# A change to a kernel

A Trainium2 kernel in raw Bass. Each change is traced through the code before it is run; then its result is given, and at the end why.

## The inputs

From the reference program:

~~~python
D_MODEL = 2048
BATCH = 1
SEQ = 256
DEPTH = 2
DEC_BATCH = 1
DEC_SEQ = 64
PAST_LEN = 256
CHUNK = 64
N_A = (DEPTH + 1) // 2
N_C = DEPTH // 2
EPS = 1e-6
RET_HEADS = 8
RET_DK = 128
RET_DV = 128
RET_WIDTH = RET_HEADS * RET_DV
POOL_WINDOWS = (2, 4, 8, 16)
POOL_GROUPS = 4
POOL_WIDTH = D_MODEL // 2
POOL_GROUP_DIM = POOL_WIDTH // POOL_GROUPS
POOL_BUF = max(POOL_WINDOWS) - 1
IN_A = 2 * RET_HEADS * RET_DK + 2 * RET_WIDTH + POOL_WIDTH
ML_HEADS = 8
ML_DK = 128
ML_DV = 256
ML_QK = ML_HEADS * ML_DK
ML_V = ML_HEADS * ML_DV
ML_CONV = 4
IN_C = 2 * ML_QK + 2 * ML_V + 2 * ML_HEADS
D_FF = 5632
FFN_CONV = 3
kernel_name = 'streaming_retention_pool_mlstm_convffn'
_drawn_inputs = setup_inputs
def setup_inputs(seed: int = 0) -> dict:
    key = jax.random.key(seed)
    ks = iter(jax.random.split(key, 40))
    nrm = lambda shape, scale: scale * jax.random.normal(next(ks), shape, jnp.float32)
    return {
        'x_prompt': nrm((BATCH, SEQ, D_MODEL), 1.0),
        'x_sample': nrm((DEC_BATCH, DEC_SEQ, D_MODEL), 1.0),
        'state_ret': nrm((N_A, DEC_BATCH, RET_HEADS, RET_DK, RET_DV), 0.3),
        'cache_pool': nrm((N_A, DEC_BATCH, POOL_BUF, POOL_WIDTH), 1.0),
        'state_mlstm_C': nrm((N_C, DEC_BATCH, ML_HEADS, ML_DK, ML_DV), 0.3),
        'state_mlstm_n': nrm((N_C, DEC_BATCH, ML_HEADS, ML_DK), 0.3),
        'state_mlstm_m': nrm((N_C, DEC_BATCH, ML_HEADS), 1.0),
        'cache_mlstm_conv': nrm((N_C, DEC_BATCH, ML_CONV - 1, 2 * ML_QK), 1.0),
        'cache_ffn_conv': nrm((DEPTH, DEC_BATCH, FFN_CONV - 1, D_FF), 1.0),
        'norm_mix': 1.0 + nrm((DEPTH, D_MODEL), 0.02),
        'norm_ffn': 1.0 + nrm((DEPTH, D_MODEL), 0.02),
        'norm_final': 1.0 + nrm((D_MODEL,), 0.02),
        'w_in_a': nrm((N_A, D_MODEL, IN_A), D_MODEL ** -0.5),
        'w_pool': nrm((N_A, POOL_GROUPS, POOL_GROUP_DIM, POOL_GROUP_DIM), POOL_GROUP_DIM ** -0.5),
        'pool_scale': 1.0 + nrm((N_A, POOL_WIDTH), 0.1),
        'w_out_a': nrm((N_A, RET_WIDTH + POOL_WIDTH, D_MODEL), (RET_WIDTH + POOL_WIDTH) ** -0.5),
        'w_in_c': nrm((N_C, D_MODEL, IN_C), D_MODEL ** -0.5),
        'conv_c_w': nrm((N_C, ML_CONV, 2 * ML_QK), 0.5),
        'conv_c_b': nrm((N_C, 2 * ML_QK), 0.01),
        'b_i': nrm((N_C, ML_HEADS), 0.1),
        'b_f': jnp.linspace(3.0, 6.0, ML_HEADS, dtype=jnp.float32)[None, :] + nrm((N_C, ML_HEADS), 0.1),
        'ml_norm': 1.0 + nrm((N_C, ML_V), 0.02),
        'w_out_c': nrm((N_C, ML_V, D_MODEL), ML_V ** -0.5),
        'w_up': nrm((DEPTH, D_MODEL, D_FF), D_MODEL ** -0.5),
        'w_gate': nrm((DEPTH, D_MODEL, D_FF), D_MODEL ** -0.5),
        'ffn_conv_w': nrm((DEPTH, FFN_CONV, D_FF), 0.6),
        'ffn_conv_b': nrm((DEPTH, D_FF), 0.01),
        'w_down': nrm((DEPTH, D_FF, D_MODEL), D_FF ** -0.5),
    }
def setup_inputs(seed=0):
    import zlib
    import numpy as np
    out = dict(_drawn_inputs(seed))
    spreads = {}
    factors = {'norm_final': 2.91, 'ml_norm': 7.11, 'ffn_conv_b': 7.157}
    for name, (base, spread) in spreads.items():
        noise = np.random.default_rng([zlib.crc32(name.encode()), seed]).standard_normal(out[name].shape)
        drawn = base * np.exp(spread * noise) if base else spread * noise
        out[name] = __import__('jax').numpy.asarray(drawn.astype(out[name].dtype))
    for name, factor in factors.items():
        out[name] = (out[name] * factor).astype(out[name].dtype)
    return out
~~~

## The kernel

This version passes the check below. Parts that the changes do not touch are left out, as marked.

~~~python
from contextlib import ExitStack, contextmanager
import numpy as np
import concourse.bass as bass
from concourse import mybir
F32 = mybir.dt.float32
F32R = mybir.dt.float32r
ALU = mybir.AluOpType
ACT = mybir.ActivationFunctionType
P = 128
D_MODEL, SEQ, DEC_SEQ, PAST_LEN = 2048, 256, 64, 256
T = SEQ + DEC_SEQ
HEADS, DK = 8, 128
# ... lines 13 to 16 left out
KT = D_MODEL // P
# ... lines 18 to 20 left out
UK, UM = 4, 2
UW = UK * UM * P
WIDE_LO = 512 - T
AHEAD = RING - 1
U_HEADS = 0
U_POOL = U_HEADS + HEADS * 8
U_OUTA = U_POOL + POOL_GROUPS * 4
U_FFN0 = U_OUTA + KT // UM * 4
FFN_UNITS = FT // UM * 8 + KT // UM * FT // UK
U_ML = U_FFN0 + FFN_UNITS
U_GATES = U_ML + 4
GATE_UNITS = 2
U_OUTC = U_ML + GATE_UNITS + HEADS * 12
U_FFN1 = U_OUTC + KT // UM * 4
UNITS = U_FFN1 + FFN_UNITS
# ... lines 36 to 38 left out
PR_FFN0 = PR_OUTA + KT // UM
FFN_PAIRS = FT + len(BLOCKS) * KT // UM
FFN_GROUPS = FFN_PAIRS // 2
OUT_GROUPS = KT // UM // 2
PR_ML = PR_FFN0 + FFN_PAIRS
PR_OUTC = PR_ML + HEADS * 3
PR_FFN1 = PR_OUTC + KT // UM
# ... lines 46 to 48 left out
        self.at, self.width = {}, 0
    def add(self, name, width):
        self.at[name] = (self.width, width)
# ... lines 52 to 66 left out
class Count:
    def __init__(self, sem):
        self.sem, self.base, self.n, self.i, self.per = sem, 0, 0, None, 0
    def inc(self, ins):
        ins.then_inc(self.sem, 1)
        self.n += 1
# ... lines 73 to 87 left out
class Unit:
    def __init__(self, first, i=None, per=0):
        assert per % RING == 0
        self.first, self.i, self.per = first, i, per
        self.slot = first % RING
    def plus(self, k):
        return Unit(self.first + k, self.i, self.per)
    def number(self, add=0):
        return self.first + add if self.i is None else self.i * self.per + (self.first + add)
    def turn(self, scale, add):
        known = self.first // RING * scale + add
        return known if self.i is None else self.i * (self.per // RING * scale) + known
    @property
    def exists(self):
        return self.first < UNITS
def trunk_kernel(nc, x_in, weights, w_pool_in, cols_in, consts_in, ret_tables_in, ret_state_in, ml_state_in,
                 y_out, ret_out, pool_out, c_out, m_out, conv_out, ffn_out, m_scratch):
    with ExitStack() as ctx:
# ... lines 106 to 115 left out
        rt = sb("rt", T)
        sq_sum, sq_one = sb("sq_sum", T), sb("sq_one", T)
        std = sb("std", T)
# ... lines 119 to 121 left out
        used = [0]
        HALF = T // 2
        def piece(width, restart=False):
            if restart:
                used[0] = 0
            at = used[0]
            used[0] += width
            assert used[0] <= WORK, used
# ... lines 130 to 135 left out
        heads_only = used[0]
        first_sq = work[:, heads_only + 6 * T:heads_only + 6 * T + 16 * T]
        q_t, k_pad = piece(T), piece(3 * P)
        k_blocks_at = used[0]
# ... lines 140 to 147 left out
        v_blocks_at = used[0]
# ... lines 149 to 181 left out
        low_both = piece(4 * T)
        low_gate, low_up = low_both[:, 0:2 * T], low_both[:, 2 * T:4 * T]
        left, left_t = piece(4 * P), piece(4 * P)
# ... lines 185 to 192 stand in the diff
            return work[:, at:at + 3 * P].rearrange("p (n s a) -> p n s a", n=3, s=4)
        k_blocks, v_blocks = token_blocks(k_blocks_at), token_blocks(v_blocks_at)
        def turned_block(turned, s, f):
# ... lines 196 to 198 left out
        def two(ap, width=T):
            return ap.rearrange("p (m t) -> p m t", m=2)
        def tile(ap, t):
            return ap[:, bass.ds(t * T, T)]
        def tiles(ap, t):
            return ap[:, bass.ds(t * T, 2 * T)]
# ... lines 205 to 208 left out
        def highs(ap, t):
            return two(ap[:, bass.ds(t * 2 * T, 4 * T)], 2 * T)[:, :, 0:T]
        def lows(ap, t):
            return two(ap[:, bass.ds(t * 2 * T, 4 * T)], 2 * T)[:, :, T:2 * T]
# ... lines 213 to 215 left out
        eps, eps4 = con[:, CON["eps"]:CON["eps"] + 1], con[:, CON["eps4"]:CON["eps4"] + 1]
        late = con[:, CON["late"]:CON["late"] + SEQ]
        def blocks(ap, width):
# ... lines 219 to 224 stand in the diff
            return gb[:, 2 * b:2 * b + 2, 0:T]
        def lows_of(b):
            return gb[:, 2 * b:2 * b + 2, T:T + WIDE_LO]
        left_bank = ab[:, 1, :].rearrange("p (u c) -> p u c", u=2)
        def both(ap):
            return ap.unsqueeze(1).to_broadcast([P, 2, T])
        def sems(text):
            return [sem(name) for name in text.split()]
# ... lines 233 to 235 left out
        zeros_ready, first_a_hi, first_w_hi, first_a, first_w = sems(
            "zeros_ready first_a_hi first_w_hi first_a first_w")
        mix_loaded, cols_loaded, con_loaded, w_pool_loaded, ret_table_loaded, ret_s0_loaded, c_loaded = sems(
            "mix_loaded cols_loaded con_loaded w_pool_loaded ret_table_loaded ret_s0_loaded c_loaded")
        ret_stored, c_stored, y_stored, rows_stored = sems("ret_stored c_stored y_stored rows_stored")
        hi_ready, lo_ready, unit_used, pair_taken = sems("hi_ready lo_ready unit_used pair_taken")
        a_hi_ready, a_ready, sq_done, pool_step = sems("a_hi_ready a_ready sq_done pool_step")
        norm_sum, norm_std, rt_ready = sems("norm_sum norm_std rt_ready")
        first_squares, first_sum, last_added, last_squares, z_ready, rt_half = sems(
            "first_squares first_sum last_added last_squares z_ready rt_half")
        dve_step, = sems("dve_step")
        qk_raw, qk_ready, ret_intra, v_tok_ready, ret_state, mix_ready = sems(
            "qk_raw qk_ready ret_intra v_tok_ready ret_state mix_ready")
        ret_scores, ret_summed, ret_sq_sum = sems("ret_scores ret_summed ret_sq_sum")
        v_turned, v_tok_act, k_turned, k_tok_ready, k_tok_act, gate_ready = sems(
            "v_turned v_tok_act k_turned k_tok_ready k_tok_act gate_ready")
        gate_tanh, ret_sq, ret_std, mix_hi = sems("gate_tanh ret_sq ret_std mix_hi")
        b_ready, = sems("b_ready")
        pooled_ready, pool_summed, pool_hi = sems("pooled_ready pool_summed pool_hi")
        conv_ready, up_ready, f_ready, gelu_ready, up_hi = sems("conv_ready up_ready f_ready gelu_ready up_hi")
        gates_dve, gates_act, gates_turned, gates_tok = sems(
            "gates_dve gates_act gates_turned gates_tok")
        rows_in_dram, m_loaded = sems("rows_in_dram m_loaded")
        qk_conv, qk_tanh_ready, qk_silu, late_ready, iw_ready, dw_ready, ml_intra, vm_tok_ready = sems(
            "qk_conv qk_tanh_ready qk_silu late_ready iw_ready dw_ready ml_intra vm_tok_ready")
        ml_scores, vm_turned, ml_summed, num_sq_ready, ml_state, ml_var, ml_std, ml_rs = sems(
# ... lines 262 to 268 stand in the diff
            out, f = [], 0
            for k in BLOCKS:
                down_unit, down_pair = unit0 + 4 * k, pair0 + k
                out.append((f, k, unit0, pair0, down_unit, down_pair))
                unit0, pair0, f = down_unit + KT // UM * (k // UK), down_pair + KT // UM, f + k
# ... lines 274 to 276 left out
        def _(sp):
            def load(u):
                if u.i is not None or u.first >= RING:
# ... lines 280 to 283 left out
            def loads(first, count):
                with sp.Fori(0, count // RING) as i:
                    for j in range(RING):
                        load(Unit(first + j, i, RING))
            def head_row(array, h):
                return array[bass.ds(h, 1)].rearrange("o p n -> p (o n)")
            def load_x(n, first, count):
                q = slice(first * T, (first + count) * T)
                sp.dma_start(x[:, q], x_in[:, q]).then_inc(x_loaded[n], 16)
            for k in range(UK):
                part = slice(k * UM * P, (k + 1) * UM * P)
# ... lines 295 to 322 left out
            first = U_HEADS + HEADS * 8 + 8
            loads(first, 8)
            sp.wait_ge(ret_state, HEADS)
            sp.dma_start(ret_out[HEADS - 1], s_new).then_inc(ret_stored, 16)
            loads(first + 8, U_FFN0 + 32 - first - 8)
# ... lines 328 to 333 left out
            def load_m(h):
                sp.dma_start(m_b, m_scratch[bass.ds(h, 1)].to_broadcast([P, TP])).then_inc(m_loaded, 16)
# ... lines 336 to 354 left out
            sp.wait_ge(ml_state, HEADS)
            sp.dma_start(c_out[HEADS - 1], c_new).then_inc(c_stored, 16)
            sp.dma_start(conv_out, conv_rows).then_inc(rows_stored, 16)
            sp.dma_start(m_out, g_m[0:HEADS, 0:2]).then_inc(rows_stored, 16)
# ... lines 359 to 374 stand in the diff
            def add_square(t, sem_, at):
                pool.wait_ge(pool_step, step.value())
                pool.wait_ge(sem_, at)
                pool.wait_ge(cols_loaded, 16)
                step.inc(nc.gpsimd.tensor_tensor(sq_one[:], tile(x, t), tile(x, t), ALU.mult))
                pool.wait_ge(pool_step, step.value())
                step.inc(nc.gpsimd.tensor_tensor(sq_sum[:], sq_sum[:], sq_one[:], ALU.add))
            def squares(norm, pair, pairs=KT // 2):
                if norm > 1:
                    pool.wait_ge(norm_sum, norm)
                step.inc(nc.gpsimd.memset(sq_sum[:], 0.0))
# ... lines 386 to 389 left out
                nc.gpsimd.tensor_copy(sq_one[:, 0:1], sq_sum[:, 0:1]).then_inc(sq_done, 1)
            squares(1, PR_OUTA)
            squares(2, PR_ML - KT // 2)
# ... lines 393 to 402 stand in the diff
                pe.wait_ge(lo_ready, u.number(1))
                if kg == 0 and taken is not None:
                    pe.wait_ge(pair_taken, taken)
                for m in range(outs):
                    for k in range(UK):
                        at = u.slot * UW + (k * outs + m) * P
                        hi, lo = high(act, kg * UK + k), low(act, kg * UK + k)
                        for n, (w, v) in enumerate(((w_hi, hi), (w_hi, lo), (w_lo, hi))):
                            last = nc.tensor.matmul(bank(b, m), w[:, at:at + P], v,
                                                    start=kg == k == n == 0,
                                                    stop=kg == groups - 1 and k == UK - 1 and n == 2)
                last.then_inc(unit_used, 1)
            def left_of(u, q, quads, act, out):
                for k in range(UK):
                    t = (q * UK + k) * 2 * T + T + WIDE_LO
# ... lines 418 to 421 left out
            def wide_quad(u, q, quads, act, taken, group, apart=False, fresh=None, out=left_bank):
# ... lines 423 to 429 left out
                def next_left():
                    if final:
                        return
                    if fresh is not None:
                        pe.wait_ge(fresh[0], fresh[1] + fresh[2] * (q + 2))
                    pe.wait_ge(hi_ready, u.number(4))
# ... lines 436 to 442 stand in the diff
                        for k in range(UK):
                            at, t = u.plus(p).slot * UW + (k * UM + m) * P, (q * UK + k) * 2 * T
                            last = nc.tensor.matmul(gb[:, 2 * p + m, :], w_hi[:, at:at + P], act[:, t:t + 512],
# ... lines 446 to 464 stand in the diff
                        low_weights(p)
                late = fresh is not None and q == quads - 2
                high_weights(0)
                if not late:
                    next_left()
                high_weights(1)
                if late:
                    next_left()
                if not low_first:
                    for p in range(2):
                        low_weights(p)
# ... lines 476 to 530 left out
            def warm_up():
                pe.wait_ge(zeros_ready, 1)
                for n in range(3):
                    small(ab[:, 1, 0:T], std[:, 0:P], std[:])
            def first_unit():
                for k in range(UK):
# ... lines 537 to 544 left out
                    for m in range(UM):
                        at, hi, lo = (k * UM + m) * P, high(a, k), low(a, k)
                        for n, (w, v) in enumerate(((w_hi, hi), (w_hi, lo), (w_lo, hi))):
                            last = nc.tensor.matmul(bank(0, m), w[:, at:at + P], v,
                                                    start=k == n == 0, stop=False)
                last.then_inc(unit_used, 1)
# ... lines 551 to 590 left out
            def ffn(unit0, pair0, k_norm, a_base, f_base, group, last=False):
                for n, (f, k, u0, p0, down_u, down_p) in enumerate(ffn_blocks(unit0, pair0)):
# ... lines 593 to 619 left out
            def gate_unit(g):
                u = Unit(U_GATES + g)
                pe.wait_ge(lo_ready, u.number(1))
                for k in range(2 * UK):
                    at, kk = u.slot * UW + k * P, g * 2 * UK + k
                    for n, v in enumerate((high(a, kk), low(a, kk))):
# ... lines 626 to 628 left out
                last.then_inc(unit_used, 1)
# ... lines 630 to 634 left out
            def ml_scores_of(h):
# ... lines 636 to 638 left out
                for n, at in enumerate((0, P, s)):
# ... lines 640 to 726 left out
        def _(act):
            def split(u):
# ... lines 729 to 731 left out
                if u.i is not None or u.first >= RING:
                    act.wait_ge(unit_used, u.number(1 - RING))
                at = u.slot * UW
                nc.scalar.activation(w_hi[:, at:at + UW], raw[:, at:at + UW], ACT.Copy).then_inc(hi_ready, 1)
            def a_upper(p, weight, sem_, at):
                act.wait_ge(sem_, at)
                act.wait_ge(mix_loaded if weight == "mix0" else cols_loaded, 16)
                for m in range(2):
                    last = nc.scalar.activation(high(a, p * 2 + m), tile(x, p * 2 + m), ACT.Copy,
                                                scale=col(weight, p * 2, m))
                last.then_inc(a_hi_ready, 1)
            def norm(k):
                act.wait_ge(norm_sum, k + 1)
                nc.scalar.activation(std[:], ab[:, 0, 0:T], ACT.Sqrt, scale=1.0 / D_MODEL, bias=eps)\
# ... lines 746 to 749 left out
            def ret_place_v(h):
                act.wait_ge(v_turned, h + 1)
                for s in (0, 2):
                    for f in range(4):
                        last = nc.scalar.activation(token_rows(v_tok, s, f), turned_block(v_blocks, s, f), ACT.Copy)
                last.then_inc(v_tok_act, 1)
            def ret_place_k(h):
                act.wait_ge(k_turned, h + 1)
                for s in (0, 2):
                    for f in range(4):
                        last = nc.scalar.activation(token_rows(k_tok, s, f), turned_block(k_blocks, s, f), ACT.Copy)
                last.then_inc(k_tok_act, 1)
            def ret_squares(h):
                act.wait_ge(ret_summed, h + 1)
                nc.scalar.activation(mix, ab[:, 3, 0:T], ACT.Copy)
# ... lines 765 to 769 left out
            def ret_mix(h):
                act.wait_ge(mix_ready, h + 1)
                act.wait_ge(cols_loaded, 16)
                nc.scalar.activation(high(b, h), mix, ACT.Copy).then_inc(mix_hi, 1)
# ... lines 774 to 783 left out
            def pool_upper(j):
                act.wait_ge(pool_summed, j + 1)
                for m in range(2):
                    last = nc.scalar.activation(high(b, HEADS + 2 * j + m), ab[:, 2 + m, 0:T], ACT.Copy,
                                                scale=col("pool_scale", 0, 2 * (POOL_GROUPS - 1 - j) + m))
                last.then_inc(pool_hi, 1)
            def first_part(k):
                act.wait_ge(x_loaded[min(k, 2)], 16)
                nc.scalar.activation(high(a, k), tile(x, k), ACT.Copy, scale=col("mix0", k))\
                    .then_inc(a_hi_ready if k % 2 else first_a_hi, 1)
                at = slice(k * UM * P, (k + 1) * UM * P)
                act.wait_ge(first_raw[k] if k < UK - 1 else raw_loaded[0], 16)
                nc.scalar.activation(w_hi[:, at], raw[:, at], ACT.Copy)\
                    .then_inc(first_w_hi if k < UK - 1 else hi_ready, 1)
            act.dma_start(cols[:, 0:KT], cols_in[:, 0:KT]).then_inc(mix_loaded, 16)
            for n, (first, count) in enumerate(((0, 1), (1, 1), (2, 2))):
                at = slice(first * T, (first + count) * T)
# ... lines 801 to 844 left out
            def place_left(group, half):
                act.wait_ge(left_turned, group + 1)
                if half == 0:
                    act.wait_ge(left_added, group)
                for tokens in (2 * half, 2 * half + 1):
                    for feats in range(4):
                        last = nc.scalar.activation(left_t_blocks[feats * 32:(feats + 1) * 32, :, tokens, :],
                                                    left_blocks[tokens * 32:(tokens + 1) * 32, :, feats, :], ACT.Copy)
                last.then_inc(left_placed, 1)
            def out_groups(unit0, pair0, weight, extra, group):
# ... lines 855 to 867 left out
                a_upper(KT // UM - 2, weight, pair_taken, pair0 + KT // UM - 1)
# ... lines 869 to 872 left out
            def ffn_gelu(g):
                act.wait_ge(conv_ready, g + 1)
                nc.scalar.activation(g_act, g_conv, ACT.Gelu_apprx_tanh).then_inc(gelu_ready, 1)
            def ffn_upper(g, t):
                act.wait_ge(up_ready, g + 1)
                act.wait_ge(cols_loaded, 16)
                nc.scalar.activation(highs(b, t), two(up), ACT.Copy).then_inc(up_hi, 1)
            def z_of(p):
                for m in range(2):
                    last = nc.scalar.activation(z_tile(p * 2 + m), two(tile(x, p * 2 + m), HALF), ACT.Copy,
                                                scale=col("final", p * 2, m))
                last.then_inc(z_ready, 1)
            def ffn(unit0, pair0, k_norm, g0, weight, next_weight, group):
                for n, (f, k, u0, p0, down_u, down_p) in enumerate(ffn_blocks(unit0, pair0)):
                    g = g0 + f // 2
                    for j in range(8):
                        split(Unit(u0 + AHEAD + j))
                        if j == 1 and n == 0:
                            a_upper(KT // UM - 1, weight, pair_taken, p0)
# ... lines 892 to 920 left out
                    else:
                        for m in range(1, 4):
                            for j in range(2 * quads):
                                split(Unit(down_u + AHEAD + 2 * quads * m + j))
                                if j in (1, 2):
# ... lines 926 to 928 left out
                                    else:
                                        act.wait_ge(pair_taken, down_p + done + 1)
                                        z_of(done)
# ... lines 932 to 934 left out
                if next_weight:
                    a_upper(KT // UM - 2, next_weight, pair_taken, down_p + KT // UM - 1)
                else:
                    act.wait_ge(pair_taken, down_p + KT // UM - 1)
                    z_of(KT // UM - 2)
            ffn(U_FFN0, PR_FFN0, 1, 0, "ffn0", "mix1", OUT_GROUPS)
            H8 = slice(0, HEADS)
# ... lines 942 to 957 left out
            def qk_tanh_of(h):
                act.wait_ge(qk_conv, h + 1)
                nc.scalar.activation(two(qk_tanh, QW), qk, ACT.Tanh, scale=0.5).then_inc(qk_tanh_ready, 1)
# ... lines 961 to 971 left out
            def ml_h(h):
                act.wait_ge(ml_rs, h + 1)
                for n in range(3):
                    last = nc.scalar.activation(h_n[:, n * ML_DV:(n + 1) * ML_DV], ab[:, n, 0:ML_DV], ACT.Copy,
# ... lines 976 to 980 left out
            def ml_upper(h):
                act.wait_ge(ml_y, h + 1)
                act.wait_ge(cols_loaded, 16)
                for m in range(2):
                    last = nc.scalar.activation(high(b, h * 2 + m), o_z[:, m * T:(m + 1) * T], ACT.Copy,
# ... lines 986 to 1003 left out
            for j in range(12 + GATE_UNITS):
                split(Unit(U_ML + AHEAD + j))
                if j == 1:
                    a_upper(KT // UM - 1, "mix1", pair_taken, PR_ML)
# ... lines 1008 to 1032 left out
            out_groups(U_OUTC, PR_OUTC, "ffn1", lambda j: ml_tail(HEADS - 1, j), OUT_GROUPS + FFN_GROUPS)
            ffn(U_FFN1, PR_FFN1, 3, FT // 2, "ffn1", None, 2 * OUT_GROUPS + FFN_GROUPS)
            nc.scalar.preload_act_table(ACT.Sqrt)
            for m in range(2):
                act.wait_ge(last_added, m + 1)
                nc.scalar.activation(sq_last[:, m * T:(m + 1) * T], tile(x, KT - 2 + m), ACT.Square)\
# ... lines 1039 to 1044 stand in the diff
            V = nc.vector
            def own():
                dve.wait_ge(dve_step, step.value())
            def split(u):
# ... lines 1049 to 1052 left out
                if u.i is None and U_GATES <= u.first < U_GATES + GATE_UNITS:
# ... lines 1054 to 1065 left out
            def norm(k):
                dve.wait_ge(norm_std, k + 1)
                V.reciprocal(rt[:], std[:]).then_inc(rt_ready, 1)
                dve.wait_ge(rt_ready, k + 1)
            def used(u_last):
                dve.wait_ge(unit_used, u_last)
            def turn_left(group, bank=1):
                dve.wait_ge(left_summed, group + 1)
                dve.wait_ge(left_placed, group * 2)
                V.transpose(left, ab[:, bank, :]).then_inc(left_turned, 1)
            def place_rest(group):
                dve.wait_ge(left_turned, group + 1)
                for tokens in (2, 3):
                    for feats in range(4):
                        last = V.tensor_copy(left_t_blocks[feats * 32:(feats + 1) * 32, :, tokens, :],
                                             left_blocks[tokens * 32:(tokens + 1) * 32, :, feats, :])
                last.then_inc(left_placed, 1)
            def left_to_x(group, p):
                dve.wait_ge(left_placed, group * 2 + 2)
                at = x[:, bass.ds(p * 2 * T, 4 * T)].rearrange("p (m t) -> p m t", m=4)[:, :, WIDE_LO:T]
                V.tensor_tensor(at, at, left_t.rearrange("p (m t) -> p m t", m=4), ALU.add).then_inc(left_added, 1)
                dve.wait_ge(left_added, group + 1)
            def add_wide_to_x(p, b, units, taken):
                own()
                used(units)
                step.inc(V.tensor_tensor(two(tiles(x, p * 2)), banks(b), two(tiles(x, p * 2)), ALU.add))
                own()
                V.tensor_tensor(two(tiles(x, p * 2))[:, :, 0:WIDE_LO], lows_of(b),
                                two(tiles(x, p * 2))[:, :, 0:WIDE_LO], ALU.add).then_inc(pair_taken, 1)
                dve.wait_ge(pair_taken, taken)
            half = slice(0, P // 2), slice(P // 2, P)
            def ret_rotated(h, units, cos, sin):
                used(units)
                for dst, swap, m in ((q_t, q_swap, 0), (k_t, k_swap, 1)):
                    V.tensor_tensor(dst, bank(0, m), cos, ALU.mult)
                    V.tensor_tensor(swap[half[0], :], bank(0, m)[half[1], :], sin[half[1], :], ALU.mult)
                    last = V.tensor_tensor(swap[half[1], :], bank(0, m)[half[0], :], sin[half[0], :], ALU.mult)
# ... lines 1103 to 1113 left out
            def first_qk_scaled():
                dve.wait_ge(qk_raw, 1)
                V.tensor_tensor(q_t, q_t, rt[:], ALU.mult)
                V.tensor_tensor(k_t, k_t, rt[:], ALU.mult).then_inc(qk_ready, 1)
# ... lines 1118 to 1126 left out
            def ret_turn_k(h):
                dve.wait_ge(ret_table_loaded, h * 16 + 16)
                step.inc(V.tensor_tensor(k_swap, k_t, ret_table[:, T:RET_TABLE], ALU.mult))
                own()
# ... lines 1131 to 1137 left out
            def ret_tail(h, j, stored=True):
                if j == 0:
                    used(h * 8 + 8)
                    V.tensor_tensor(v_t, bank(1, 0), rt[:], ALU.mult)
                    V.tensor_tensor(z_g, bank(1, 1), rt[:], ALU.mult).then_inc(pair_taken, 1)
# ... lines 1143 to 1161 left out
                if j == 6:
                    dve.wait_ge(gate_ready, h + 1)
                    dve.wait_ge(ret_std, h + 1)
                    step.inc(V.tensor_tensor(mix, mix, gate, ALU.mult))
                    step.inc(V.reciprocal(o_rs, o_std))
                    own()
# ... lines 1168 to 1173 left out
            def pool_steps(j, units, then=None):
                used(units)
# ... lines 1176 to 1179 left out
                ext, dst, other = two(pool_ext, EXT), two(pool_a, EXT), two(pool_b, EXT)
# ... lines 1181 to 1185 left out
                V.tensor_tensor(ext[:, :, POOL_BUF:POOL_BUF + SEQ], src[:, :, 0:SEQ], both(rt[:])[:, :, 0:SEQ],
                                ALU.mult)
                V.tensor_tensor(ext[:, :, s0:EXT], src[:, :, SEQ:T], both(rt[:])[:, :, SEQ:T], ALU.mult)\
# ... lines 1189 to 1197 left out
                for level in range(j + 1):
                    shift = 1 << level
                    width -= shift
                    step.inc(V.tensor_tensor(dst[:, :, 0:width], src[:, :, shift:shift + width],
                                             src[:, :, 0:width], ALU.add))
                    own()
# ... lines 1204 to 1207 left out
                step.inc(V.tensor_tensor(src[:, :, p0:p0 + 16], src[:, :, p0:p0 + 16],
                                         fix.unsqueeze(1).to_broadcast([P, 2, 16]), ALU.mult))
                own()
                V.scalar_tensor_tensor(two(pooled)[:, :, 0:SEQ], src[:, :, p0:p0 + SEQ], 1.0 / w,
                                       ext[:, :, POOL_BUF:POOL_BUF + SEQ], ALU.mult, ALU.subtract)
                V.scalar_tensor_tensor(two(pooled)[:, :, SEQ:T], src[:, :, d0:d0 + DEC_SEQ], 1.0 / w,
# ... lines 1214 to 1220 left out
            def first_part(k):
# ... lines 1222 to 1231 left out
                at = slice(k * UM * P, (k + 1) * UM * P)
                V.tensor_tensor(w_lo[:, at], raw[:, at], w_hi[:, at].bitcast(F32), ALU.subtract)\
                    .then_inc(first_w if k < UK - 1 else lo_ready, 1)
            V.memset(std[:], 0.0).then_inc(zeros_ready, 1)
# ... lines 1236 to 1249 left out
            step.inc(V.tensor_tensor(first_sq[:, 0:w], first_sq[:, 0:w], first_sq[:, w:2 * w], ALU.add))
            own()
# ... lines 1252 to 1254 left out
            for w in (4 * T, 2 * T):
                step.inc(V.tensor_tensor(first_sq[:, 0:w], first_sq[:, 0:w], first_sq[:, w:2 * w], ALU.add))
                own()
            V.tensor_tensor(first_sq[:, 0:T], first_sq[:, 0:T], first_sq[:, T:2 * T], ALU.add).then_inc(first_sum, 1)
            split(Unit(10))
            for j in range(8):
                split(Unit(8 + AHEAD + j))
                if j == 0:
                    norm(0)
                    V.memset(two(pool_ext, EXT)[:, :, 0:POOL_BUF], 0.0)
# ... lines 1265 to 1267 left out
                    V.tensor_tensor(cos_r, con[:, CON["cos"]:CON["cos"] + T], rt[:], ALU.mult)
                    step.inc(V.tensor_tensor(sin_r, con[:, CON["sin"]:CON["sin"] + T], rt[:], ALU.mult))
# ... lines 1270 to 1357 left out
            def ffn_conv(layer, t, g):
# ... lines 1359 to 1361 left out
                for n in range(FFN_CONV):
                    for m in range(2):
# ... lines 1364 to 1367 left out
                        else:
                            if m == 0:
                                own()
                            ins = V.scalar_tensor_tensor(conv[:, m, :], ext[:, m, n:n + GW], w, conv[:, m, :],
# ... lines 1372 to 1377 left out
            def ffn_up(units, group, u):
# ... lines 1379 to 1381 left out
                V.tensor_tensor(two(up), banks(1), r, ALU.mult).then_inc(pair_taken, 1)
# ... lines 1383 to 1401 left out
            def ffn_lower(g, t):
                dve.wait_ge(up_hi, g + 1)
                V.tensor_tensor(lows(b, t), two(up), highs(b, t).bitcast(F32), ALU.subtract).then_inc(f_ready, 1)
# ... lines 1405 to 1502 left out
            def gates(j):
                if j == 0:
# ... lines 1505 to 1512 left out
                    step.inc(V.scalar_tensor_tensor(g_f[H8, :], g_f[H8, :], cols[H8, COL["b_f"]:COL["b_f"] + 1],
                                                    g_l[H8, :], ALU.add, ALU.add))
                    own()
                    V.scalar_tensor_tensor(g_e[H8, :], g_f[H8, :], -1.0, g_f[H8, :], ALU.mult, ALU.max)\
                        .then_inc(gates_dve, 1)
                if j == 1:
# ... lines 1519 to 1522 left out
                    step.inc(V.reciprocal(g_e[H8, :], g_b[H8, :]))
                    own()
                    step.inc(V.tensor_tensor(g_u[H8, :], g_u[H8, :], g_e[H8, :], ALU.mult))
                if j == 2:
                    dve.wait_ge(gates_act, 2)
                    own()
                    step.inc(V.tensor_tensor(g_l[H8, :], g_l[H8, :], g_u[H8, :], ALU.subtract))
                    own()
                    step.inc(V.scalar_tensor_tensor(g_f[H8, :], g_f[H8, :], 0.0, g_l[H8, :], ALU.min,
                                                    ALU.subtract))
                    own()
# ... lines 1534 to 1536 left out
                    step.inc(ins)
                    own()
                    step.inc(V.tensor_tensor(g_pair[H8, 0:T], g_i[H8, :], g_b[H8, :], ALU.subtract))
                    own()
                    V.tensor_tensor_scan(g_rows[H8, 0:SEQ], g_pair[H8, 0:SEQ], g_pair[H8, 0:SEQ], 0.0,
                                         ALU.max, ALU.max)
                    step.inc(V.tensor_tensor_scan(g_rows[H8, SEQ:T], g_pair[H8, SEQ:T], g_pair[H8, SEQ:T],
                                                  cols[H8, COL["m0"]:COL["m0"] + 1], ALU.max, ALU.max))
                    own()
# ... lines 1546 to 1553 left out
            def ml_qk(h, units, b):
                used(units)
                ext, z = two(qk_ext, QE), qk
# ... lines 1557 to 1559 left out
                V.tensor_tensor(ext[:, :, 3:3 + SEQ], banks(b)[:, :, 0:SEQ], both(rt[:])[:, :, 0:SEQ], ALU.mult)
                V.tensor_tensor(ext[:, :, s0:QE], banks(b)[:, :, SEQ:T], both(rt[:])[:, :, SEQ:T], ALU.mult)\
# ... lines 1562 to 1564 left out
                for n in range(ML_CONV):
                    for m in range(2):
# ... lines 1567 to 1570 left out
                        else:
                            if m == 0:
                                own()
                            ins = V.scalar_tensor_tensor(z[:, m, :], ext[:, m, n:n + QW], w, z[:, m, :],
                                                         ALU.mult, ALU.add)
                    if n < ML_CONV - 1:
                        step.inc(ins)
# ... lines 1578 to 1581 left out
            def ml_silu(h):
                dve.wait_ge(qk_conv, h + 1)
                dve.wait_ge(qk_tanh_ready, h + 1)
                V.scalar_tensor_tensor(qk, two(qk_tanh, QW), 1.0, qk, ALU.add, ALU.mult).then_inc(qk_silu, 1)
            def gate_of(n, h, at=0):
                return g_tok[:, bass.ds(h + (n * P + at), 1)]
            def ml_late(h):
                dve.wait_ge(m_loaded, h * 16 + 16)
                for n, (dst, src, t) in enumerate(((0, 0, SEQ), (SEQ, P, P), (TP, SEQ, P))):
# ... lines 1591 to 1602 left out
            def ml_v(h, units, b):
                used(units)
                V.tensor_tensor(two(vm_pad, TP)[:, :, 0:T], banks(b), both(rt[:]), ALU.mult).then_inc(pair_taken, 1)
# ... lines 1606 to 1621 left out
            def ml_var_of(h):
                den = ab[:, 0:3, ML_DV:VW]
                step.inc(V.scalar_tensor_tensor(floor_.unsqueeze(2), den, -1.0,
                                                blocks(g_tok, P)[:, :, bass.ds(h + 64, 1)], ALU.mult, ALU.max))
                own()
                step.inc(V.tensor_tensor(floor_.unsqueeze(2), floor_.unsqueeze(2), den, ALU.max))
                own()
                step.inc(V.scalar_tensor_tensor(floor_sq, floor_, EPS, floor_, ALU.mult, ALU.mult))
                step.inc(V.tensor_reduce(m_std, blocks(num_sq, ML_DV), mybir.AxisListType.X, ALU.add))
                own()
                step.inc(V.scalar_tensor_tensor(m_std, m_std, 1.0 / ML_DV, floor_sq, ALU.mult, ALU.add))
                own()
                V.tensor_scalar(m_std, m_std, 2.0 ** -110, 2.0 ** 110, ALU.max, ALU.min).then_inc(ml_var, 1)
            def ml_rs_of(h):
                dve.wait_ge(ml_std, h + 1)
                V.reciprocal(m_rs, m_std).then_inc(ml_rs, 1)
            def ml_o(h, units, b):
                used(units)
                V.tensor_tensor(two(o_z), banks(b), both(rt[:]), ALU.mult).then_inc(pair_taken, 1)
            def ml_gate(h):
                dve.wait_ge(o_tanh_ready, h + 1)
                dve.wait_ge(h_turned, h + 1)
                V.scalar_tensor_tensor(two(o_z), two(o_tanh), 1.0, ab[:, 0:2, 0:T], ALU.add, ALU.mult)\
# ... lines 1645 to 1658 left out
            def ml_steps(h, j, first, b):
                if j == 4:
                    ml_qk(h, first + 4, b)
# ... lines 1662 to 1667 left out
                if j == 8:
                    ml_v(h, first + 8, 1 - b)
# ... lines 1670 to 1676 left out
            V.memset(two(qk_ext, QE)[:, :, 0:3], 0.0)
            V.memset(qk_pad.rearrange("p (m t) -> p m t", m=2)[:, :, QW:QP], 0.0)
            V.memset(two(vm_pad, TP)[:, :, T:TP], 0.0)
# ... lines 1680 to 1683 left out
            for j in range(12 + GATE_UNITS):
                if j == 0:
                    add_wide_to_x(KT // UM - 1, 1, U_ML, PR_ML)
# ... lines 1687 to 1689 left out
                if j == 2:
                    a_lower(KT // UM - 2, "mix1", 23)
                    a_lower(KT // UM - 1, "mix1", 24)
# ... lines 1693 to 1724 left out
            with counted(dve, HEADS // 2 - 1, [(step, 16)]) as i:
                for d in range(2):
                    first = i * 24 + (U_ML + GATE_UNITS + 24 + 12 * d)
                    for j in range(12):
                        split(Unit(U_ML + AHEAD + GATE_UNITS + 24 + 12 * d + j, i, 24))
                        if j == 0:
                            ml_o(i * 2 + (1 + d), first, 1 - d)
                        ml_tail(i * 2 + (1 + d), j)
                        ml_steps(i * 2 + (2 + d), j, first, d)
            def extra_c(j):
                if j == 0:
                    ml_o(HEADS - 1, U_OUTC, 1)
                    split(Unit(U_OUTC + AHEAD))
                ml_tail(HEADS - 1, j)
            out_groups(U_OUTC, PR_OUTC, "ffn1", 24, extra_c, OUT_GROUPS + FFN_GROUPS, bank=3)
# ... lines 1740 to 1761 stand in the diff
    pos = np.arange(T, dtype=np.float32)
    assert PAST_LEN == SEQ
    inv = (1.0 / (np.float32(10000.0) ** np.linspace(0.0, 1.0, DK // 2, dtype=np.float32))).astype(np.float32)
    ang = (pos[:, None] * inv[None, :]).astype(np.float32).astype(np.float64).T
# ... lines 1766 to 1768 left out
        at, width = CON.at[name]
# ... lines 1770 to 1788 left out
def units_of(w):
    k, m = w.shape
    return w.reshape(k // (UK * P), UK, P, m // (UM * P), UM * P).transpose(3, 0, 2, 1, 4).reshape(-1, P, UW)
def kernel(**inputs):
# ... lines 1793 to 1795 left out
    weights = np.zeros((UNITS, P, UW), np.float32)
# ... lines 1797 to 1819 left out
    for layer, at in ((0, U_FFN0), (1, U_FFN1)):
        f = 0
        for k in BLOCKS:
            rows = slice(f * P, (f + k) * P)
# ... lines 1824 to 1827 left out
            n = KT // UM * (k // UK)
# ... lines 1829 to 1842 left out
        at, width = COL.at[name]
# ... lines 1844 to 1891 left out
~~~

## The check

Each version is built for the chip and then run in the instruction-level simulator with its race detector on. The run must end, and the outputs must be finite and agree with the reference within bounds. A version can fail by a data race, a semaphore race, a deadlock, NaN or inf, wrong values, a read of memory that it has not written, or a refusal by the build. The simulator fills memory that was never written with NaN and refuses most reads of bytes that still belong to an earlier tile.

## Change 1, to the kernel above

~~~diff
--- before.py
+++ after.py
@@ -185,8 +185,8 @@
         left_blocks, left_t_blocks = (v.rearrange("p (m b t) -> p m b t", m=4, b=4) for v in (left, left_t))
         sq_last, z = piece(2 * T), piece(KT * T)
         sq_before = low_gate
-        def y_piece(ap, g):
-            return ap[:, g * KT // 2 * HALF:(g + 1) * KT // 2 * HALF]
+        def y_piece(ap, half, first, last):
+            return ap[:, (half * KT + first) * HALF:(half * KT + last) * HALF]
         def z_tile(t):
             return z.rearrange("p (h k t) -> p h k t", h=2, k=KT)[:, :, t, :]
         def token_blocks(at):
@@ -219,6 +219,7 @@
             return ap.rearrange("p (n t) -> p n t", n=3)[:, :, 0:width]
         gb = ctx.enter_context(nc.psum_tensor("gb", [P, 4, 512], F32))
         ab = ctx.enter_context(nc.psum_tensor("ab", [P, 4, 512], F32))
+        rt_halves = ab[:, 3, 0:HALF], ab[:, 2, 0:HALF]
         def bank(b, m):
             return gb[:, 2 * b + m, 0:T]
         def banks(b):
@@ -262,7 +263,8 @@
             "ml_scores vm_turned ml_summed num_sq_ready ml_state ml_var ml_std ml_rs")
         h_ready, h_turned, o_tanh_ready, ml_y, ml_y_hi, ml_b_ready = sems(
             "h_ready h_turned o_tanh_ready ml_y ml_y_hi ml_b_ready")
-        y_ready, y_ready_pool = sems("y_ready y_ready_pool")
+        y_ready, y_ready_pool, rt_copied, last_high, last_low = sems(
+            "y_ready y_ready_pool rt_copied last_high last_low")
         gate_scaled, left_summed, left_turned, left_placed, left_added, squares_before = sems(
             "gate_scaled left_summed left_turned left_placed left_added squares_before")
         def ffn_blocks(unit0, pair0):
@@ -359,16 +361,24 @@
             loads(U_OUTC + 12, UNITS - U_OUTC - 12)
             sp.wait_ge(f_ready, FT)
             sp.dma_start(ffn_out, ffn_rows[:]).then_inc(rows_stored, 16)
-            for g in range(4):
-                if g == 1:
-                    sp.wait_ge(y_ready_pool, 1)
-                else:
-                    sp.wait_ge(y_ready, max(g, 1))
-                sp.dma_start(y_piece(y_out, g), y_piece(z, g)).then_inc(y_stored, 16)
+            def store_y(half, first, last):
+                sp.dma_start(y_piece(y_out, half, first, last), y_piece(z, half, first, last)).then_inc(y_stored, 16)
+            sp.wait_ge(y_ready, 1)
+            store_y(0, 0, 6)
+            sp.wait_ge(y_ready_pool, 1)
+            store_y(0, 6, 11)
+            sp.wait_ge(y_ready, 2)
+            store_y(1, 0, 6)
+            sp.wait_ge(y_ready_pool, 2)
+            store_y(0, 11, 16)
+            sp.wait_ge(y_ready, 3)
+            store_y(1, 6, 12)
+            sp.wait_ge(y_ready, 4)
+            store_y(1, 12, 16)
             sp.wait_ge(ret_stored, 16 * HEADS)
             sp.wait_ge(c_stored, 16 * HEADS)
             sp.wait_ge(rows_stored, 16 * 4)
-            sp.wait_ge(y_stored, 16 * 4)
+            sp.wait_ge(y_stored, 16 * 6)
         @block.gpsimd
         def _(pool):
             step = Count(pool_step)
@@ -393,10 +403,11 @@
             squares(3, PR_OUTC)
             squares(4, PR_END - KT // 2, KT // 2 - 2)
             pool.wait_ge(z_ready, KT // UM)
-            pool.wait_ge(rt_half, 1)
-            y = y_piece(z, 1).rearrange("p (k t) -> p k t", k=KT // 2)
-            nc.gpsimd.tensor_tensor(y, y, rt[:, 0:HALF].unsqueeze(1).to_broadcast([P, KT // 2, HALF]), ALU.mult)\
-                .then_inc(y_ready_pool, 1)
+            pool.wait_ge(rt_copied, 1)
+            for first, last in ((6, 11), (11, 16)):
+                y = y_piece(z, 0, first, last).rearrange("p (k t) -> p k t", k=last - first)
+                nc.gpsimd.tensor_tensor(y, y, rt[:, 0:HALF].unsqueeze(1).to_broadcast([P, last - first, HALF]),
+                                        ALU.mult).then_inc(y_ready_pool, 1)
         @block.tensor
         def _(pe):
             def unit(u, kg, groups, act, b, taken=None, outs=UM):
@@ -436,7 +447,7 @@
                     last = left_of(u.plus(2), q + 1, quads, act, out)
                     if q + 1 == quads - 1:
                         last.then_inc(left_summed, 1)
-                def high_weights(p):
+                def high_weights(p, told=False):
                     if q == 0:
                         pe.wait_ge(pair_taken, taken + p)
                     for m in range(UM):
@@ -446,19 +457,23 @@
                                                     start=q == k == 0, stop=final and low_first and k == UK - 1)
                     if low_first:
                         last.then_inc(unit_used, 1)
-                def low_weights(p):
+                    elif told:
+                        last.then_inc(last_high, 1)
+                def low_weights(p, told=False):
                     pe.wait_ge(lo_ready, u.number(p + 1))
                     for m in range(UM):
                         for k in range(UK):
                             at, t = u.plus(p).slot * UW + (k * UM + m) * P, (q * UK + k) * 2 * T
                             last = nc.tensor.matmul(bank(p, m), w_lo[:, at:at + P], act[:, t:t + T],
                                                     start=False, stop=final and not low_first and k == UK - 1)
+                        if told and m == 0:
+                            last.then_inc(last_low, 1)
                     if not low_first:
                         last.then_inc(unit_used, 1)
                 if apart and final:
                     for p in range(2):
-                        high_weights(p)
-                        low_weights(p)
+                        high_weights(p, p == 1)
+                        low_weights(p, p == 1)
                     return
                 if low_first:
                     for p in range(2):
@@ -1039,6 +1054,8 @@
                     .then_inc(last_squares, 1)
             z_of(KT // UM - 1)
             norm(4)
+            act.wait_ge(rt_half, 1)
+            nc.scalar.activation(rt[:, 0:HALF], rt_halves[0], ACT.Copy).then_inc(rt_copied, 1)
         @block.vector
         def _(dve):
             step = Count(dve_step)
@@ -1740,22 +1757,24 @@
             ffn(1, U_FFN1, PR_FFN1, 3, FT // 2, "ffn1", None, 32, 2 * OUT_GROUPS + FFN_GROUPS)
             before = x[:, (KT - 4) * T:(KT - 2) * T]
             V.tensor_tensor(sq_before, before, before, ALU.mult).then_inc(squares_before, 1)
-            used(UNITS)
-            for m in range(2):
-                step.inc(V.tensor_tensor(tile(x, KT - 2 + m), bank(1, m), tile(x, KT - 2 + m), ALU.add))
+            dve.wait_ge(last_high, 1)
+            t = two(tiles(x, KT - 2))[:, :, 0:WIDE_LO]
+            step.inc(V.tensor_tensor(t, lows_of(1), t, ALU.add))
             own()
             for m in range(2):
-                t = x[:, (KT - 2 + m) * T:(KT - 2 + m) * T + WIDE_LO]
-                V.tensor_tensor(t, lows_of(1)[:, m, :], t, ALU.add).then_inc(last_added, 1)
+                if m == 0:
+                    dve.wait_ge(last_low, 1)
+                else:
+                    used(UNITS)
+                V.tensor_tensor(tile(x, KT - 2 + m), bank(1, m), tile(x, KT - 2 + m), ALU.add).then_inc(last_added, 1)
             dve.wait_ge(norm_std, 5)
             dve.wait_ge(z_ready, KT // UM)
-            for tokens in range(2):
-                at = slice(tokens * HALF, (tokens + 1) * HALF)
-                V.reciprocal(rt[:, at], std[:, at]).then_inc(rt_half, 1)
-                dve.wait_ge(rt_half, tokens + 1)
-                for half in range(tokens + 1):
-                    y = y_piece(z, 2 * tokens + half).rearrange("p (k t) -> p k t", k=KT // 2)
-                    V.tensor_tensor(y, y, rt[:, at].unsqueeze(1).to_broadcast([P, KT // 2, HALF]), ALU.mult)\
+            for half, pieces in enumerate((((0, 6),), ((0, 6), (6, 12), (12, 16)))):
+                V.reciprocal(rt_halves[half], std[:, half * HALF:(half + 1) * HALF]).then_inc(rt_half, 1)
+                dve.wait_ge(rt_half, half + 1)
+                for first, last in pieces:
+                    y = y_piece(z, half, first, last).rearrange("p (k t) -> p k t", k=last - first)
+                    V.tensor_tensor(y, y, rt_halves[half].unsqueeze(1).to_broadcast([P, last - first, HALF]), ALU.mult)\
                         .then_inc(y_ready, 1)
     return nc
 def shape_constants():
~~~

### Trace

1. The hunks in order.
- `y_piece` takes `half, first, last`: columns `(half*16+first)*160` to `(half*16+last)*160` of `z` and `y_out`.
- `rt_halves`: PSUM `ab` bank 3 and `ab` bank 2, columns 0:160.
- New semaphores `rt_copied`, `last_high`, `last_low`.
- SP: six stores instead of four; `y_stored` target 96.
- GpSimd: waits `rt_copied`, two multiplies on half 0, k 6:11 and 11:16.
- PE `high_weights(p, told)`: increments `last_high` when `told` and not `low_first`.
- PE `low_weights(p, told)`: increments `last_low` after m = 0; `told` is `p == 1` under `apart and final`.
- ACT: copies `rt_halves[0]` to `rt[:, 0:HALF]` after `rt_half` 1.
- DVE tail: `lows_of(1)` is added after `last_high`, `bank(1, 0)` after `last_low`, `bank(1, 1)` after `used(UNITS)`; reciprocals go to PSUM; four multiplies read PSUM.

2. Constants: T = 320, HALF = 160, KT = 16, WIDE_LO = 512 − 320 = 192, UM = 2, UK = 4. `gb` is [128, 4, 512] fp32, so each index of dim 1 is one 2 KiB bank. `bank(1, m)` is `gb[:, 2+m, 0:320]`. `lows_of(1)` is `gb[:, 2:4, 320:512]`. Both lie in `gb` banks 2 and 3.

3. PE in the final quad with `apart`, p = 1. Does `last_high` fire? It needs `low_first` false; its definition is left out. The old DVE code fits either value. If `low_first` were true, neither `elif told` nor `dve.wait_ge(last_high, 1)` would be met, and DVE would hang. This is left open here. The case `low_first` false is followed, since it is the only one in which the DVE tail runs.

4. With `low_first` false, `high_weights(1, True)` issues 8 matmuls: m = 0, k = 0..3 into `gb[:, 2, :]`, m = 1, k = 0..3 into `gb[:, 3, :]`, all 512 columns. The last one increments `last_high`. Then `low_weights(1, True)` waits `pe.wait_ge(lo_ready, u.number(2))` and issues 4 matmuls into `bank(1, 0)` = `gb[:, 2, 0:320]`, `last_low` on the fourth, then 4 into `gb[:, 3, 0:320]`, `unit_used` on the last. The Trainium skill, "TensorE: Matmul & The Clock Gate", states that matmuls start and end in program order, so each increment covers the matmuls before it.

5. DVE after `dve.wait_ge(last_high, 1)` runs `V.tensor_tensor(t, lows_of(1), t, ALU.add)`. It reads banks 2 and 3, columns 320:512, all 128 partitions. Those bytes are final: `low_weights` writes only columns 0:320. So the addresses do not overlap.

6. Is this read ordered against the 8 low matmuls into the same two banks? The only PE wait between `last_high` and those matmuls is `lo_ready`. Does `lo_ready` come from DVE after the read? It is incremented in DVE's `split(u)`, inside `ffn(1, ...)` for the last units, and that call precedes the tail in DVE's program; no `split` follows the read. So `lo_ready` was signalled before the read and orders nothing. No PE line waits on `dve_step`, which is what the read increments. On DVE the wait `last_low` stands after the read, not before it, and `used(UNITS)` comes later still.

7. So from the moment `last_high` rises, PE writes `gb` bank 2 (four matmuls of 320 columns), then bank 3, on all four quadrants, while DVE reads 2 × 192 columns of banks 2 and 3 on all four quadrants. The Trainium skill, "PSUM — Partial Sum Buffer", states that a TensorE write and a VectorE read on one bank and quadrant collide even at disjoint columns, raise `PSUM_COLLISION`, and must be guarded by bank, not by address. The old code held both reads behind `used(UNITS)`; the diff moves the `lows_of(1)` read in front of it. This is an unordered pair on banks 2 and 3, and it is missing an edge on every schedule.

8. The later adds. m = 0: `bank(1, 0)` is read after `last_low`; PE by then writes only bank 3, a different bank. m = 1: `used(UNITS)` covers the last matmul. The `own()` between the low add and these adds orders the two updates of `x` tiles 14 and 15, columns 0:192. `last_added` still reaches 1 and 2, matching ACT's `act.wait_ge(last_added, m + 1)`. These two are ordered.

9. `apart and final` could be met in more than one call (for example the first `ffn`); the callers are left out. If so, `last_high` would already be at least 1 and the read would be earlier still, which only widens step 7.

10. `rt_halves`. VectorE writes fp32 to PSUM, a 4-byte type, which is legal. Each multiply has one PSUM input and one SBUF input `y`, also legal. GpSimd reads `rt` in SBUF, written by ACT's copy, behind `rt_copied`. Earlier users of `ab` banks 2 and 3: whether the last FFN uses them as `out` of `left_of` is in lines left out; DVE's reciprocal stands behind `norm_std` 5, which follows PE's norm sum.

11. ACT copy against DVE. After the first reciprocal increments `rt_half` to 1, ACT reads `ab[:, 3, 0:160]`, and DVE, past `dve.wait_ge(rt_half, 1)`, reads the same bank in the multiply of piece (0, 0, 6). No semaphore separates the two. The PSUM page cited in step 7 counts a ScalarE read with a VectorE read of one bank and quadrant as a collision as well. This is a second unordered pair, later in the tail. The second reciprocal goes to bank 2, which ACT does not touch.

12. Coverage and counts. Half 0: DVE k 0:6, GpSimd 6:11 and 11:16. Half 1: DVE 0:6, 6:12, 12:16. All 32 blocks are scaled once. `y_ready` 1 → (0,0,6), 2 → (1,0,6), 3 → (1,6,12), 4 → (1,12,16); `y_ready_pool` 1 → (0,6,11), 2 → (0,11,16). The SP waits match. Six stores × 16 = 96 = `16 * 6`. The last end is (16+16) × 160 = 5120 = KT × T, in bounds. The two GpSimd multiplies touch disjoint columns. ACT waits on `rt_half` after `norm(4)`, which DVE needs first, so no cycle forms.

13. Weighing. The first fault met is step 7: the DVE read of `lows_of(1)` in `gb` banks 2 and 3 has no order against PE's `w_lo` matmuls into those banks. Step 11 is a second bank conflict on `ab` bank 3, met later. A hang would need `low_first` true, which no printed line shows. Values and counts are otherwise consistent, so a detector that compared only byte ranges and ignored read pairs would see nothing; with bank conflicts counted, the forecast is a data race by PSUM bank conflict.

Verdict before the run: it fails with a data race (chance of passing: 22 in 100).

### Result

The version failed with a data race.

~~~text
PsumBankConflict: PSUM bank conflict (core 0): DVE READ(gb) and the earlier PE WRITE(gb) both use PSUM bank 2, partitions 0-31, and nothing orders them: the earlier instruction is PE instruction #15238 and engine DVE is only synchronized with PE instructions through #15234.
Prior Instruction I-17610 :  PE Matmult out=[dt.float32@gb_set+1024:[[2048, 128], [1, 320]]] in=[dt.float32r@b_set+7040:[[10240, 128], [1, 320]], dt.float32r@w_lo_set+1792:[[4096, 128], [1, 128]]] start_tensor_calc=False stop_tensor_calc=True tile_size=(128, 128) tile_position=(0, 0)  update:S[last_low]++1
Current Instruction I-24522 : DVE TensorTensor wait:S[last_high]>=1 out=[dt.float32@x_set+4480:[[5120, 128], [320, 2], [1, 192]]] in=[dt.float32@gb_set+1344:[[2048, 128], [512, 2], [1, 192]], dt.float32@x_set+4480:[[5120, 128], [320, 2], [1, 192]]] op=AluOpType.add  update:S[dve_step]++1
~~~

## Trying a fix

Step 7 found it: DVE's `lows_of(1)` read waits only for `last_high` (#15234), while PE's fourth low matmul (#15238, `last_low`) writes `gb` bank 2. Each bank's read needs that bank's last low matmul first. Step 11's shared `ab` bank 3 needs `rt_copied` before DVE's multiply.

~~~diff
--- before.py
+++ after.py
@@ -264,6 +264,6 @@
         h_ready, h_turned, o_tanh_ready, ml_y, ml_y_hi, ml_b_ready = sems(
             "h_ready h_turned o_tanh_ready ml_y ml_y_hi ml_b_ready")
-        y_ready, y_ready_pool, rt_copied, last_high, last_low = sems(
-            "y_ready y_ready_pool rt_copied last_high last_low")
+        y_ready, y_ready_pool, rt_copied, last_low = sems(
+            "y_ready y_ready_pool rt_copied last_low")
         gate_scaled, left_summed, left_turned, left_placed, left_added, squares_before = sems(
             "gate_scaled left_summed left_turned left_placed left_added squares_before")
@@ -448,5 +448,5 @@
                     if q + 1 == quads - 1:
                         last.then_inc(left_summed, 1)
-                def high_weights(p, told=False):
+                def high_weights(p):
                     if q == 0:
                         pe.wait_ge(pair_taken, taken + p)
@@ -458,6 +458,4 @@
                     if low_first:
                         last.then_inc(unit_used, 1)
-                    elif told:
-                        last.then_inc(last_high, 1)
                 def low_weights(p, told=False):
                     pe.wait_ge(lo_ready, u.number(p + 1))
@@ -473,5 +471,5 @@
                 if apart and final:
                     for p in range(2):
-                        high_weights(p, p == 1)
+                        high_weights(p)
                         low_weights(p, p == 1)
                     return
@@ -1758,8 +1756,4 @@
             before = x[:, (KT - 4) * T:(KT - 2) * T]
             V.tensor_tensor(sq_before, before, before, ALU.mult).then_inc(squares_before, 1)
-            dve.wait_ge(last_high, 1)
-            t = two(tiles(x, KT - 2))[:, :, 0:WIDE_LO]
-            step.inc(V.tensor_tensor(t, lows_of(1), t, ALU.add))
-            own()
             for m in range(2):
                 if m == 0:
@@ -1767,4 +1761,7 @@
                 else:
                     used(UNITS)
+                t = x[:, (KT - 2 + m) * T:(KT - 2 + m) * T + WIDE_LO]
+                step.inc(V.tensor_tensor(t, lows_of(1)[:, m, :], t, ALU.add))
+                own()
                 V.tensor_tensor(tile(x, KT - 2 + m), bank(1, m), tile(x, KT - 2 + m), ALU.add).then_inc(last_added, 1)
             dve.wait_ge(norm_std, 5)
@@ -1773,4 +1770,5 @@
                 V.reciprocal(rt_halves[half], std[:, half * HALF:(half + 1) * HALF]).then_inc(rt_half, 1)
                 dve.wait_ge(rt_half, half + 1)
+                dve.wait_ge(rt_copied, 1)
                 for first, last in pieces:
                     y = y_piece(z, half, first, last).rearrange("p (k t) -> p k t", k=last - first)
~~~

Bank 2 is read after `last_low`, when PE writes only bank 3, and bank 3 after `used(UNITS)`. `own()` orders both updates of each `x` tile, and `last_added` still reaches 2. ACT's copy ends before DVE reads `ab` bank 3; it needs only `rt_half` 1, already signalled, so no cycle forms. The remaining risk is an earlier user of `ab` banks 2 or 3 in lines left out, which is less likely than a pass. Chance of passing: 85 in 100.

The patched version passed the check.

The run confirms that the reported pair on `gb` bank 2 is gone and that the counts hold. It does not prove the `rt_copied` wait on its own, and the patched version was not run on a chip. The patch cures the fault by ordering each bank's reads. It gives up the `lows_of(1)` read at `last_high`: the bank 2 part now waits for `last_low`, still ahead of `used(UNITS)`, and the bank 3 part waits for `used(UNITS)` as in the original. DVE's first multiply now waits for ACT's copy. "it needs only `rt_half` 1" omits `norm(4)`, which `norm_std` 5 already covers.

## Why change 1 failed

The Trainium skill, "PSUM — Partial Sum Buffer", states that two engines on one bank and quadrant collide at any address, and the check applies that rule to this pair. In the original kernel `used(UNITS)` stood before every read of the last pair's banks. On a chip an overlap would raise `PSUM_COLLISION` and could corrupt the values read (not run).

The same page's rule covers two readers, which is the case of step 11; no run reported that pair.

The trace in hindsight. Steps 6 and 7 decided it, and they hold.

The message settles step 3: `stop_tensor_calc=True` on the `w_lo` matmul means `low_first` is false, so `last_high` fires. Step 3's claim that the old DVE code fits either value is false: with `low_first` true, this branch would raise `unit_used` after the `w_hi` matmuls and before the `w_lo` ones, so `used(UNITS)` would not have ordered the old reads, and the original kernel passed. The message likely settles step 9 too, since DVE is synchronized through #15234, four instructions before #15238, which fits a single firing. Step 9's remark that an earlier firing "only widens step 7" is false: `last_low` would have fired early as well, and the bank 2 read of step 8 would have lost its order. It also settles part of step 13's doubt: for these two accesses to PSUM by two engines, the detector counts banks, not byte ranges. Whether it reports two reads is not shown.

Step 6 rested on left-out lines for DVE's `split` raising `lo_ready` and for PE's waits; step 10 did so for earlier users of `ab` banks 2 and 3, and the pass of the patched version reports no conflict there. Step 11's pair was never run unordered to its end: the first version stopped before it, and the patched version orders it by `rt_copied`.

To carry over. When a change moves a VectorE or ScalarE read of PSUM to an earlier semaphore, list every access by another engine, matmuls included, that is ordered neither before that increment nor after the read, and check its bank and quadrant, not its columns. Disjoint columns of one bank and quadrant still need an order between two engines.
